# A change to a kernel

A Trainium2 kernel in raw Bass. Each change is traced through the code before it is run; then its result is given, and at the end why.

## The inputs

From the reference program:

~~~python
D_MODEL = 1024
BATCH = 1
SEQ = 256
DEPTH = 1
CHUNK = 64
N_META = 16
Q_BLOCK = 128
EPS = 1e-6
GLA_HEADS = 4
GLA_DK = 64
GLA_DV = 128
GLA_GATE_RANK = 16
GLA_TAU = 16.0
GLA_QK = GLA_HEADS * GLA_DK
GLA_VW = GLA_HEADS * GLA_DV
MLA_HEADS = 4
MLA_Q_RANK = 256
MLA_KV_RANK = 128
MLA_NOPE = 128
MLA_ROPE = 64
MLA_V = 128
MLA_OUT = MLA_HEADS * MLA_V
ROPE_BASE = 10000.0
D_MIX = GLA_VW + MLA_OUT
IN_WIDTHS = (GLA_QK, GLA_QK, GLA_VW, GLA_VW, GLA_GATE_RANK, MLA_Q_RANK, MLA_KV_RANK, MLA_ROPE)
D_IN = sum(IN_WIDTHS)
N_GROUPS = 8
EXPERTS_PER_GROUP = 8
N_EXPERTS = N_GROUPS * EXPERTS_PER_GROUP
TOP_K = 2
D_EXPERT = 512
MOE_BLOCK = 128
DEPTH_2 = 2
N_MEM = 256
N_MIXERS = 2
D_MIX_2 = D_MODEL
XA_HEADS = 4
XA_HEAD_DIM = D_MODEL // 16
D_XA = XA_HEADS * XA_HEAD_DIM
D_TOK = D_MIX_2 - D_XA
CONV_WIDTH = 3
ML_HEADS = 4
ML_HEAD_DIM = D_TOK // ML_HEADS
ML_CHUNK = 64
QK_CONV_WIDTH = 4
D_FF = 256 * int(math.ceil(8 * D_MODEL / 3 / 256))
LN_EPS = 1e-5
def setup_inputs(seed=0):
    out = dict(first_inputs(seed))
    for name, value in second_inputs(seed + 1).items():
        if name != "x":
            out[name + "_2"] = value
    return out
def setup_inputs(seed=0):
    import zlib
    import numpy as np
    out = dict(_drawn_inputs(seed))
    spreads = {}
    factors = {'gla_out_norm': 17.936,
     'mla_q_norm': 5.203,
     'mla_kv_norm': 6.314,
     'router_group_b': 33.719,
     'router_expert_b': 21.985,
     'head_norm_g_2': 29.938,
     'gla_b_a': 3.688,
     'ffn_norm': 7.242}
    for name, (base, spread) in spreads.items():
        noise = np.random.default_rng([zlib.crc32(name.encode()), seed]).standard_normal(out[name].shape)
        drawn = base * np.exp(spread * noise) if base else spread * noise
        out[name] = __import__('jax').numpy.asarray(drawn.astype(out[name].dtype))
    for name, factor in factors.items():
        out[name] = (out[name] * factor).astype(out[name].dtype)
    return out
~~~

## The kernel

This version passes the check below. Parts that the changes do not touch are left out, as marked.

~~~python
import numpy as np
from contextlib import ExitStack
import concourse.bass as bass
from concourse import mybir
F32 = mybir.dt.float32
I32 = mybir.dt.int32
ALU = mybir.AluOpType
ACT = mybir.ActivationFunctionType
AX = mybir.AxisListType
P = 128
D = 1024
KD = D // P
S = 256
TT = S // P
META = 16
L = S + META
# ... lines 17 to 23 left out
MH, NOPE, ROPE, MV = 4, 128, 64, 128
# ... lines 25 to 31 left out
QUAD = P // SLOT
# ... lines 33 to 38 left out
SLOTS = 8
XCHUNKS = 3 * NE
XH, XD = 4, 64
NM = 256
# ... lines 43 to 45 left out
FC = 256
NFC = FF // FC
ALPHA = 4.0 ** 0.25
CW, QW = 3, 4
class Chain:
    def __init__(self, sem):
        self.sem, self.n = sem, 0
# ... lines 53 to 56 left out
    def mark(self, ins):
        self.n += 1
        ins.then_inc(self.sem, 1)
        return self.n
# ... lines 61 to 94 left out
class Front:
    def __init__(self, K, M, E, Y):
        self.K, self.M, self.E, self.Y, self.nc, self.ps, self.dram = K, M, E, Y, K.nc, K.ps, K.dram
        sem = K.sem
# ... lines 99 to 105 left out
    def sync(self, sp):
        K, M, Y, ld, dram = self.K, self.M, self.Y, self.ld, self.dram
# ... lines 108 to 124 left out
        for half in range(2):
            lo = half * ROPE
# ... lines 127 to 162 left out
    def tensor(self, pe):
        K, M, Y, ps, ld = self.K, self.M, self.Y, self.ps, self.ld
        uS = M.uT
        us = M.uT[:, :, META:L]
        def group(o, lhs, rhs):
            for k in range(KD):
                i = pe.matmul(o, lhs(k), rhs(k), start=(k == 0), stop=(k == KD - 1))
            return i
# ... lines 171 to 274 left out
        for n, (b, lo) in enumerate(((3, 0), (3, S), (0, 0), (0, S))):
# ... lines 276 to 285 left out
        def scores(qt, bank, n):
            for hh in range(MH):
                b, lo = bank(hh)
# ... lines 289 to 397 left out
        Y, ps = self.Y, self.ps
# ... lines 399 to 413 left out
        K, M, ps = self.K, self.M, self.ps
# ... lines 415 to 417 left out
        K, M, Y, ps, ld, dram = self.K, self.M, self.Y, self.ps, self.ld, self.dram
# ... lines 419 to 438 left out
        for dst, src in small:
# ... lines 440 to 540 left out
        K, ps = self.K, self.ps
# ... lines 542 to 549 left out
    def vector(self, v):
        K, M, ps, ld = self.K, self.M, self.ps, self.ld
# ... lines 552 to 635 left out
        def highest(n, src):
            v.wait_ge(self.mla, MLA["s0"] + n)
            c(v.tensor_reduce(M.mx[:, 2 * n:2 * n + 2], src, AX.X, ALU.max))
            v.tensor_scalar(M.mx[:, 2 * n:2 * n + 2], M.mx[:, 2 * n:2 * n + 2], -SCALE, None, ALU.mult).then_inc(self.v_mla, 1)
# ... lines 640 to 737 left out
        K, M = self.K, self.M
        at = [M.gtm[:, 0:2 * TT * NE // (RANKS - 1) + 1, :].rearrange("p e r -> p (e r)")[:, n * TT * NE:(n + 1) * TT * NE]
              .rearrange("p (t e) -> p t e", t=TT) for n in range(2)]
        for n, mark in enumerate((M.x1, M.x2)):
# ... lines 742 to 747 left out
        K, M, ps = self.K, self.M, self.ps
# ... lines 749 to 765 left out
        K, M, ps = self.K, self.M, self.ps
# ... lines 767 to 769 left out
        K, M = self.K, self.M
# ... lines 771 to 787 left out
        K.pc(g, g.affine_select(out=K.earlier[:, :], in_=K.ones[:, :], compare_op=ALU.is_gt, fill=0.0, base=0, pattern=[[1, P]],
                                channel_multiplier=-1))
# ... lines 790 to 823 left out
class Experts:
    def __init__(self, K, E, N, X, front):
        sem = K.sem
        self.front = front
        self.K, self.E, self.N, self.X, self.nc, self.ps = K, E, N, X, K.nc, K.ps
        self.spent = sem("e_spent")
# ... lines 830 to 846 left out
    def sync(self, sp):
        K, E = self.K, self.E
        src = [K.dram["expert_w_" + kind][0].rearrange("e (p k) n -> e p (k n)", p=P) for kind in ("gate", "up", "down")]
        for c in range(SLOTS, XCHUNKS):
            if c == 3 * QUAD * OVER_AT:
                used = self.over(sp)
# ... lines 853 to 864 left out
            dst = E.W[:, c % SLOTS, :]
# ... lines 866 to 879 left out
            else:
                sp.wait_ge(self.spent, c - SLOTS + 1)
                dst = dst.rearrange("p (e k n) -> p e k n", e=QUAD, k=2)
                for k in range(2):
                    sp.dma_start(dst[:, :, k, :], expert_chunk(K, c)[:, :, k, :]).then_inc(self.half[c % QUAD] if k else E.arrived[c % SLOTS], 16)
    def tensor(self, pe):
        K, E, N, ps = self.K, self.E, self.N, self.ps
        def gather(sem=None):
# ... lines 888 to 917 left out
        def out_of_slice(c, m, f2):
# ... lines 919 to 927 left out
            i.then_inc(self.spent, 1)
# ... lines 929 to 953 left out
        def wait_chunk(c):
            pe.wait_ge(E.arrived[c % SLOTS], 16 * (c // SLOTS + 1 + 2 * (c >= SLOTS)))
# ... lines 956 to 959 left out
        for q in range(QUADS):
# ... lines 961 to 964 left out
            into(0, at % SLOTS, q % 2, 2 * q + 1, first=(q == 0), within=(lambda: mixing(0)) if q == 0 else None).then_inc(self.spent, QUAD)
# ... lines 966 to 977 left out
            into(1, (at + QUAD) % SLOTS, q % 2, first=(q == 0)).then_inc(self.spent, QUAD)
# ... lines 979 to 981 left out
            if q < QUADS - 1:
                wait_four(at + 2 * QUAD)
                out_of((at + 2 * QUAD) % SLOTS).then_inc(self.spent, QUAD)
# ... lines 985 to 1002 left out
            if q == OVER_AT - 1:
                x = q % 2
                used = self.over(pe)
# ... lines 1006 to 1023 left out
    def scalar(self, a):
        K, E, N, ps, dram = self.K, self.E, self.N, self.ps, self.K.dram
# ... lines 1026 to 1031 left out
        for q in range(QUADS):
            at = 3 * QUAD * q
            a.wait_ge(self.spent, at + QUAD)
# ... lines 1035 to 1046 left out
            if q == 4:
                a.wait_ge(self.ln_mm, 1)
                a.activation(N.lnT[:, :], ps[:, 7, 0:170], ACT.Copy).then_inc(self.ln_out, 1)
            a.wait_ge(self.h_mm, q + 1)
            a.activation(E.hT[:, :, :], ps[:, 0, :].rearrange("p (f n) -> p f n", f=4), ACT.Copy).then_inc(self.h_out, 1)
# ... lines 1052 to 1055 left out
            a.wait_ge(self.spent, at + 3 * QUAD)
            a.activation(E.y[:, :], ps[:, 2:4, :].rearrange("p b n -> p (b n)"), ACT.Copy).then_inc(self.y_out, 1)
            if q == OVER_AT - 1:
                x = q % 2
                used = self.over(a)
                with a.Fori(0, OVER_QUADS) as o:
                    with a.If(used > o * QUAD):
# ... lines 1063 to 1067 left out
                        a.activation(E.hT[:, :, :], ps[:, 0, :].rearrange("p (f n) -> p f n", f=4), ACT.Copy).then_inc(self.o_h_out, 1)
                        a.wait_ge(self.o_done, o + 1)
                        a.wait_ge(self.o_mix_out, o + 1)
                        a.activation(E.y[:, :], ps[:, 2:4, :].rearrange("p b n -> p (b n)"), ACT.Copy).then_inc(self.o_y, 1)
    def last_tail(self, a):
        K, E, N, ps = self.K, self.E, self.N, self.ps
        for m in range(2):
            cols = slice(m * 512, (m + 1) * 512)
            a.wait_ge(self.spent, XCHUNKS - 2 + 2 * m)
            a.activation(E.y[:, cols], ps[:, 2 + m, :], ACT.Copy).then_inc(self.y_out, 1)
# ... lines 1078 to 1085 left out
    def vector(self, v):
        K, E, N, ps = self.K, self.E, self.N, self.ps
# ... lines 1088 to 1101 left out
        def choose(q):
# ... lines 1103 to 1118 left out
            v.tensor_tensor(E.mix[:, :, :], E.one[:, 0, :, :], E.one[:, 1, :, :], ALU.add).then_inc(self.mixed, 1)
# ... lines 1120 to 1127 left out
        for q in range(QUADS):
# ... lines 1129 to 1134 left out
            v.wait_ge(self.spent, at + 2 * QUAD)
# ... lines 1136 to 1148 left out
            if q == OVER_AT - 1:
                x = q % 2
                used = self.over(v)
# ... lines 1152 to 1170 left out
RING = 8
FPOS = 3 * NFC
AT_CONV = FPOS
AT_FFN = [0, FPOS + 14, 2 * FPOS + 14, 3 * FPOS + 31]
AT_LSTM = 3 * FPOS + 14
CHUNKS = 4 * FPOS + 31
SUMS = 5
TAIL = 3
# ... lines 1179 to 1184 stand in the diff
def sum_before(n, x):
    order = [(m, y) for m in range(4) for y in range(FPOS)]
    for m, y in reversed(order[:order.index((n, x))]):
        if sum_slot(m, y) == sum_slot(n, x):
            return m, y
def whole(K, M, E, N, X, Y, out):
    nc, ps, sem, dram, h = K.nc, K.ps, K.sem, K.dram, K.h
    names = ("spent", "used", "sum", "post", "hsum", "tx", "lone", "kept", "act", "hid", "bank", "mv", "root", "zn", "turned", "xt_v", "xt_a", "rows", "stored",
             "ld_lstm")
# ... lines 1194 to 1200 stand in the diff
    moe = Experts(K, E, N, X, front)
    W = X.ring
    wg = [dram["ffn_w_gate_2"][n // 2, n % 2].rearrange("(k p) n -> p k n", p=P) for n in range(4)]
# ... lines 1204 to 1210 left out
    OUT_K = [3, 0, 1, 2]
    E, QE = CW - 1, QW - 1
    SC = XD ** -0.5
    w8 = lambda i: W[:, i % RING, :].rearrange("p (k c) -> p k c", k=KD)
# ... lines 1215 to 1217 left out
    rowg = lambda j: dram["final_norm"] if j == 0 else dram["ln_g_2"][(j - 1) // 3, (j - 1) % 3]
    rowb = lambda j: dram["ln_b_2"][(j - 1) // 3, (j - 1) % 3]
    gT = lambda j, k: N.lnT[:, 8 * j + k:8 * j + k + 1]
# ... lines 1221 to 1226 stand in the diff
        @block.sync
        def _(sp):
            def load(i, dst, src):
                if i >= RING:
                    sp.wait_ge(s["spent"], i - RING + 1)
                elif i == 0:
                    sp.wait_ge(moe.spent, XCHUNKS - QUAD)
                sp.dma_start(dst, src).then_inc(arrived[i % RING], 16)
# ... lines 1235 to 1258 left out
            for t in range(TT):
                for m in range(2):
                    sp.wait_ge(s["rows"], 6 * TT + 2 * t + m + 1)
# ... lines 1262 to 1264 left out
        def _(pe):
# ... lines 1266 to 1281 left out
            def ffn(n, j):
                at, t0, t1 = AT_FFN[n], slice(0, P), slice(P, S)
                def product(c, p):
                    bank, lo = GU[p]
                    bank += 4 if c % 2 == 0 else 0
                    for which in range(2):
                        i = at + 2 * c + which
                        w, m = w8(i), N.sums[:, sum_slot(n, 2 * c + which), :, :].rearrange("p j (k f) -> p j k f", k=4)
                        for k in range(4):
                            a, b = {1: (w[:, k, 0:P], N.xT[:, k, t0]), 2: (w[:, 4 + k, 0:P], N.xT[:, 4 + k, t0]),
                                    3: (m[:, 3, k, :], N.xT[:, 4 + k, t1]), 4: (w[:, 4 + k, P:FC], N.xs[:, 3, k, :]),
                                    5: (m[:, 0, k, :], N.xs[:, 0, k, :]), 6: (m[:, 1, k, :], N.xs[:, 1, k, :]),
                                    7: (m[:, 2, k, :], N.xs[:, 2, k, :])}[p]
                            mm = pe.matmul(ps[:, bank, lo + which * P:lo + (which + 1) * P], a, b, start=(k == 0), stop=(k == 3))
                        if p == 1 and which:
                            mm.then_inc(s["lone"], 1)
                        if p == 6:
                            mm.then_inc(s["used"], 1)
                        if p == 4:
                            mm.then_inc(s["spent"], 1)
                def plain(c):
# ... lines 1303 to 1316 stand in the diff
                    w, m = w2(i), N.sums[:, sum_slot(n, 2 * NFC + c), :, :]
                    a, b = {1: (N.hT[:, c, 0, :], w[:, 0, 0:512]), 2: (N.hT[:, c, 2, :], w[:, 1, 0:512]),
                            3: (N.hs[:, q, 3, :], w[:, 1, 512:D]), 4: (N.hT[:, c, 3, :], m[:, 3, :]),
                            5: (N.hs[:, q, 0, :], m[:, 0, :]), 6: (N.hs[:, q, 1, :], m[:, 1, :]), 7: (N.hs[:, q, 2, :], m[:, 2, :])}[p]
                    mm = pe.matmul(ps[:, DB[p], :], a, b, start=(c == 0), stop=(c == NFC - 1))
                    if p == 4:
                        mm.then_inc(s["spent"], 1)
                    elif c == NFC - 1:
                        mm.then_inc(s["bank"], 1)
                def wait_down(c):
                    wait_chunk(pe, at + 2 * NFC + c)
                    pe.wait_ge(s["sum"], FPOS * n + 2 * NFC + c + 1)
# ... lines 1329 to 1338 left out
                mixed(0)
                mixed(1)
# ... lines 1341 to 1352 stand in the diff
                for c in range(2, NFC - TAIL):
                    wait_down(c)
# ... lines 1355 to 1365 left out
            def group(i, bank):
                wait_chunk(pe, i)
                for f2 in range(2):
                    for k in range(KD):
                        mm = pe.matmul(ps[:, bank, f2 * S:(f2 + 1) * S], w8(i)[:, k, f2 * P:(f2 + 1) * P], N.xT[:, k, :],
                                       start=(k == 0), stop=(k == KD - 1))
                mm.then_inc(s["spent"], 1)
            def tile_group(i, bank, t):
                if t == 0:
                    wait_chunk(pe, i)
                for f2 in range(2):
                    for k in range(KD):
                        mm = pe.matmul(ps[:, bank, f2 * S + t * P:f2 * S + (t + 1) * P], w8(i)[:, k, f2 * P:(f2 + 1) * P],
                                       N.xT[:, k, t * P:(t + 1) * P], start=(k == 0), stop=(k == KD - 1))
                return mm
            def scores(layer):
                pe.wait_ge(xs["qx"], layer + 1)
                for t in range(TT):
                    for pair in range(2):
                        for par in range(2):
                            rows = slice(64 * par, 64 * (par + 1))
                            mm = pe.matmul(ps[:, 4 + 2 * t + par, pair * NM:(pair + 1) * NM], X.qx[rows, pair, t * P:(t + 1) * P],
                                           K.memk[rows, layer, pair, :], start=True, stop=True)
                mm.then_inc(xs["xs_mm"], 1)
            def turn_p(layer):
                pe.wait_ge(xs["share"], layer + 1)
# ... lines 1392 to 1395 left out
                i.then_inc(xs["xt_mm"], 1)
            def attend(layer):
                pe.wait_ge(xs["xt_out"], layer + 1)
                for m2 in range(2):
                    for m in range(2):
                        for par in range(2):
                            hh, turned = 2 * m2 + par, 2 * par + m2
                            mm = pe.matmul(ps[XD * par:XD * (par + 1), 4, m2 * S:(m2 + 1) * S], K.memv[:, layer, m, hh * XD:(hh + 1) * XD],
                                           X.xpT[:, turned::XH, m, :], start=(m == 0), stop=(m == 1))
                mm.then_inc(xs["xy_mm"], 1)
            def out_part(at, n, t, m):
                for k2 in range(2):
                    mm = pe.matmul(yb(t, m), X.mixT[:, 2 * OUT_K[n] + k2, t * P:(t + 1) * P], w2(at + n)[:, k2, m * 512:(m + 1) * 512],
                                   start=(n == 0 and k2 == 0), stop=(n == 3 and k2 == 1))
                if t == 1 and m == 1:
                    mm.then_inc(s["spent"], 1)
                elif n == 3:
                    mm.then_inc(s["bank"], 1)
            def out_memory(at, layer):
                wait_chunk(pe, at)
                pe.wait_ge(xs["xy_out"], layer + 1)
# ... lines 1417 to 1430 left out
            def conv():
                at = AT_CONV
                first_tile(1)
                tile_group(at, 0, 0)
                turn(1, 1)
                tile_group(at + 1, 1, 0)
# ... lines 1437 to 1458 stand in the diff
                out_memory(at + 10, 0)
                out_rest(at + 10, tail, 2)
            def lstm():
                at = AT_LSTM
                def gates(t):
                    for k in range(KD):
                        for f2 in range(2):
                            pe.matmul(ps[32 * f2:32 * f2 + HH, 0, t * P:(t + 1) * P], X.wgate[:, k, f2 * HH:(f2 + 1) * HH],
                                      N.xT[:, k, t * P:(t + 1) * P], start=(k == 0), stop=(k == KD - 1))
# ... lines 1468 to 1475 left out
                tile_group(at, 1, 1).then_inc(s["spent"], 1)
                tile_group(at + 1, 2, 1).then_inc(s["spent"], 1)
# ... lines 1478 to 1483 left out
                pe.wait_ge(ls["pad"], 1)
                group(at + 5, 2)
                pe.wait_ge(ls["pad"], 2)
# ... lines 1487 to 1489 left out
                for hh in range(HH):
                    mm = pe.matmul(ps[:, 6 + hh // 2, (hh % 2) * S:(hh % 2 + 1) * S], X.rowsel[:, hh, :], X.Mr[:, :],
                                   start=True, stop=True)
                mm.then_inc(ls["bc_mm"], 1)
# ... lines 1494 to 1498 left out
                def token_group(i, bank):
                    wait_chunk(pe, i)
                    for t in range(TT):
                        for k in range(KD):
                            mm = pe.matmul(ps[:, bank, t * FC:(t + 1) * FC], N.xT[:, k, t * P:(t + 1) * P], w8(i)[:, k, :],
                                           start=(k == 0), stop=(k == KD - 1))
                    mm.then_inc(s["spent"], 1)
                pe.wait_ge(ls["pad"], 3)
                token_group(at + 7, 0)
                pe.wait_ge(ls["col"], 1)
                pe.wait_ge(ls["pad"], 4)
                token_group(at + 8, 1)
                pe.wait_ge(ls["pad"], 5)
                token_group(at + 9, 2)
                PART = [(0, 1, 0), (2, 1, 64), (3, 4, 0), (5, 4, 64)]
                pe.wait_ge(ls["silu"], 6)
                pe.wait_ge(xs["xy_out"], 2)
# ... lines 1516 to 1519 left out
                for st in range(TT):
                    for hh in range(HH):
                        A = PART[hh][0]
                        pe.matmul(shared(hh, st), X.cv[:, 6 + A, st * P:(st + 1) * P], X.cv[:, A, st * P:S], start=(hh < 2), stop=False)
                for st in range(TT):
                    for hh in range(HH):
                        B, lo = PART[hh][1:]
                        mm = pe.matmul(shared(hh, st), X.cv[lo:lo + 64, 6 + B, st * P:(st + 1) * P], X.cv[lo:lo + 64, B, st * P:S],
                                       start=False, stop=(hh >= 2))
                mm.then_inc(ls["sc_mm"], 1)
                pe.wait_ge(ls["pad"], 6)
                token_group(at + 10, 3)
                pe.wait_ge(ls["pt"], 4)
                for t in range(TT):
                    for hh in range(HH):
                        o = ps[:, 4 + 2 * t + hh // 2, (hh % 2) * 256:(hh % 2) * 256 + HD + 1]
                        for st in range(t + 1):
                            mm = pe.matmul(o, X.wt[:, st, hh, t * P:(t + 1) * P], X.va[:, st, hh, :], start=(st == 0), stop=(st == t))
                mm.then_inc(ls["num_mm"], 1)
# ... lines 1539 to 1565 left out
        def _(a):
            def load_rows(j):
                a.wait_ge(s["rows"], TT * j)
# ... lines 1569 to 1578 left out
            def spread(j, t):
                a.wait_ge(s["turned"], 4 * j + 2 * t + 2)
                for k in range(4):
                    src = ps[:, turned_at(j, t) + 1, k * P:(k + 1) * P]
                    dst = N.xT[:, 4 + k, t * P:(t + 1) * P]
                    if j:
                        i = a.activation(dst, src, ACT.Identity, scale=gT(j, 4 + k), bias=bT(j, 4 + k))
                    else:
                        i = a.activation(dst, src, ACT.Copy, scale=gT(j, 4 + k))
# ... lines 1588 to 1590 left out
            def ffn(n, j, first=False):
                at = AT_FFN[n]
                if first:
                    for f2 in range(2):
                        a.dma_start(X.bg[32 * f2:32 * f2 + HH, :], dram["b_gates_2"][0, f2 * HH:(f2 + 1) * HH].unsqueeze(1)).then_inc(s["ld_lstm"], 16)
                    a.dma_start(X.hg[:, :], dram["head_norm_g_2"][0].rearrange("h d -> (h d)").partition_broadcast(P)).then_inc(s["ld_lstm"], 16)
# ... lines 1597 to 1608 stand in the diff
                    if c < NFC - 2:
                        keep(c + 2)
                    if c == 2:
                        load_rows(j + 1)
                a.wait_ge(s["bank"], BANK_AT[j + 1] + 1)
                a.activation(N.pd[:, :], ps[:, DB[1], :], ACT.Copy).then_inc(s["kept"], 1)
                warm_root()
                norm(j + 1)
            def exps(layer):
                a.wait_ge(xs["xmax"], layer + 1)
                for n in range(TT * XH):
                    a.activation(X.xp[:, n, :], ps[:, 4 + n // 2, (n % 2) * NM:(n % 2 + 1) * NM], ACT.Exp, bias=X.xmx[:, n:n + 1],
                                 scale=SC, accum_out=X.xsum[:, n:n + 1]).then_inc(xs["xp"], 1)
            def p_out(layer):
                a.wait_ge(xs["xt_mm"], layer + 1)
# ... lines 1624 to 1639 stand in the diff
                load_rows(5)
                a.wait_ge(ls["na"], 1)
                K.ac(a, a.activation(X.fe[:, :], X.fe[:, :], ACT.Exp))
# ... lines 1643 to 1645 left out
                exps(1)
                p_out(1)
                for g in range(6):
                    a.wait_ge(ls["conv"], g + 1)
                    a.activation(X.cv[:, 2 * g:2 * g + 2, :], X.cv[:, 2 * g:2 * g + 2, :], ACT.Silu).then_inc(ls["silu"], 1)
# ... lines 1651 to 1656 left out
                for n in range(3):
                    a.wait_ge(s["spent"], AT_LSTM + 11 + n)
# ... lines 1659 to 1674 left out
        def _(v):
            c = lambda i: K.vc(v, i)
            def summed(j, t, m, scale, last):
                if 2 * t + m < 3:
                    v.wait_ge(s["bank"], BANK_AT[j] + 2 * t + m + 1)
                else:
                    v.wait_ge(s["spent"], last)
# ... lines 1682 to 1686 left out
            def scaled(j, t):
                v.wait_ge(s["root"], TT * (j - 1) + t + 1)
                c(v.reciprocal(N.root[:, t:t + 1], N.root[:, t:t + 1]))
                for m in range(2):
                    hm = h[:, t, m * 512:(m + 1) * 512]
                    v.tensor_scalar(hm, hm, N.mv[:, t, 0:1], N.root[:, t:t + 1], ALU.subtract, ALU.mult).then_inc(s["zn"], 1)
            def spread(j, t):
                v.wait_ge(s["turned"], 4 * j + 2 * t + 1)
                for k in range(4):
                    src = ps[:, turned_at(j, t), k * P:(k + 1) * P]
                    dst = N.xT[:, k, t * P:(t + 1) * P]
# ... lines 1698 to 1702 left out
            def rows(j):
                v.wait_ge(moe.ld_rows, 16 if j == 0 else 16 + 32 * j)
                for t in range(TT):
                    v.wait_ge(s["turned"], 4 * j + 2 * t + 2)
                    if j:
                        c(v.tensor_tensor(h[:, t, :], h[:, t, :], N.g[:, :], ALU.mult))
                        v.tensor_tensor(h[:, t, :], h[:, t, :], N.b[:, :], ALU.add).then_inc(s["rows"], 1)
                    else:
                        v.tensor_tensor(h[:, t, :], h[:, t, :], N.g[:, :], ALU.mult).then_inc(s["rows"], 1)
# ... lines 1712 to 1720 left out
            def merged(n, j, scale, last):
                add = lambda t, m, x: K.vc.mark(v.scalar_tensor_tensor(out=h[:, t, m * 512:(m + 1) * 512], in0=x, scalar=scale,
                                                                       in1=h[:, t, m * 512:(m + 1) * 512], op0=ALU.mult, op1=ALU.add))
                after = lambda n: v.wait_ge(K.vc.sem, n)
                got = lambda n: v.wait_ge(s["bank"], BANK_AT[j] + n)
# ... lines 1726 to 1732 stand in the diff
                c(add_last(0, 0, prod(2), scale))
                stats(0, 0)
                got(3)
                u2 = both(0, N.pd[:, :], prod(6))
                got(4)
                after(u2)
                u4 = both(1, N.ud[:, 0, :], prod(5))
                y = add(1, 0, N.ud[:, 0, :])
                after(u4)
# ... lines 1742 to 1758 left out
                v.wait_ge(s["spent"], last)
# ... lines 1760 to 1770 left out
            def last_rows(t):
# ... lines 1772 to 1775 left out
                centred = [K.vc.mark(v.scalar_tensor_tensor(out=h[:, t, m], in0=h[:, t, m], scalar=N.mv[:, t, 0:1], in1=N.g[:, m],
                                                            op0=ALU.subtract, op1=ALU.mult)) for m in cols]
                for m, n in zip(cols, centred):
                    v.wait_ge(K.vc.sem, n)
                    v.scalar_tensor_tensor(out=h[:, t, m], in0=h[:, t, m], scalar=N.root[:, t:t + 1], in1=N.b[:, m],
                                           op0=ALU.mult, op1=ALU.add).then_inc(s["rows"], 1)
            def add_last(t, m, x, scale):
                hm = h[:, t, m * 512:(m + 1) * 512]
                return v.scalar_tensor_tensor(out=hm, in0=x, scalar=scale, in1=hm, op0=ALU.mult, op1=ALU.add)
            def weight_sums(n, x):
                i, before = AT_FFN[n] + x, sum_before(n, x)
# ... lines 1787 to 1793 stand in the diff
                o = N.sums[:, sum_slot(n, x), :, :]
                if x < 2 * NFC:
                    o, w = o.rearrange("p j (k f) -> p j k f", k=4), w8(i)
                    a11, a12, a21, a22 = w[:, 0:4, 0:P], w[:, 4:8, 0:P], w[:, 0:4, P:FC], w[:, 4:8, P:FC]
                    first = K.vc.mark(v.tensor_tensor(o[:, 0], a21, a22, ALU.add))
                    v.tensor_tensor(o[:, 2], a11, a21, ALU.subtract)
                    v.wait_ge(K.vc.sem, first)
                    c(v.tensor_tensor(o[:, 1], o[:, 0], a11, ALU.subtract))
                    v.tensor_tensor(o[:, 3], a12, o[:, 1], ALU.subtract).then_inc(s["sum"], 1)
                else:
                    w = w2(i)
                    b11, b12, b21, b22 = w[:, 0, 0:512], w[:, 0, 512:D], w[:, 1, 0:512], w[:, 1, 512:D]
                    first = K.vc.mark(v.tensor_tensor(o[:, 0], b12, b11, ALU.subtract))
                    v.tensor_tensor(o[:, 2], b22, b12, ALU.subtract)
# ... lines 1808 to 1814 stand in the diff
                first = K.vc.mark(v.tensor_tensor(N.xs[:, 0], b12, b11, ALU.subtract))
                v.tensor_tensor(N.xs[:, 2], b22, b12, ALU.subtract)
                v.wait_ge(K.vc.sem, first)
                c(v.tensor_tensor(N.xs[:, 1], b22, N.xs[:, 0], ALU.subtract))
                v.tensor_tensor(N.xs[:, 3], b21, N.xs[:, 1], ALU.subtract).then_inc(s["tx"], 1)
            def ffn(n, j):
                at = AT_FFN[n]
# ... lines 1822 to 1828 stand in the diff
                    base = 4 if cc % 2 == 0 else 0
# ... lines 1830 to 1836 stand in the diff
                    v.wait_ge(K.vc.sem, u2)
                    u3 = K.vc.mark(v.tensor_tensor(u(1), u(0), prod(7), ALU.add))
                    u4 = K.vc.mark(v.tensor_tensor(u(2), u(0), prod(5), ALU.add))
                    v.wait_ge(K.vc.sem, u3)
                    v.tensor_tensor(o(1, 1), u(1), prod(5), ALU.add)
                    v.wait_ge(K.vc.sem, u4)
                    v.tensor_tensor(o(0, 1), u(2), prod(3), ALU.add)
                    v.tensor_tensor(o(1, 0), u(1), prod(4), ALU.add).then_inc(s["post"], 1)
                def hidden(cc):
                    v.wait_ge(s["act"], NFC * n + cc + 1)
                    v.tensor_tensor(N.hT[:, cc, :, :], N.act[:, cc % 2, :, :], N.cb[:, cc % 2, :, 1, :], ALU.mult).then_inc(s["hid"], 1)
                def hidden_sums(cc):
                    v.wait_ge(s["hid"], NFC * n + cc + 1)
                    if cc >= 4:
                        v.wait_ge(s["spent"], at + 2 * NFC + cc - 3)
                    o, x = N.hs[:, cc % 4], N.hT[:, cc]
                    first = K.vc.mark(v.tensor_tensor(o[:, 0], x[:, 1], x[:, 3], ALU.add))
                    v.tensor_tensor(o[:, 2], x[:, 0], x[:, 1], ALU.subtract)
# ... lines 1855 to 1861 stand in the diff
                    post(cc)
                    weight_sums(n, 2 * cc + 4)
                    weight_sums(n, 2 * cc + 5)
                    hidden(cc)
                    if cc == 0:
                        rows(j)
                    if cc >= NFC - 2:
                        for m in range(2):
                            hidden_sums(2 * (cc - NFC + 2) + m)
                for cc in range(4, NFC):
                    weight_sums(n, 2 * NFC + cc)
# ... lines 1873 to 1877 left out
            def queries(layer, bank, at):
                v.wait_ge(s["spent"], at + 1)
                v.tensor_copy(X.qx[:, :, :], ps[:, bank, :].rearrange("p (j t) -> p j t", j=2)).then_inc(xs["qx"], 1)
            def highest(layer):
                v.wait_ge(xs["xs_mm"], layer + 1)
                c(v.tensor_reduce(X.xmx[:, :], ps[:, 4:8, :].rearrange("p b (n m) -> p (b n) m", n=2), AX.X, ALU.max))
                v.tensor_scalar(X.xmx[:, :], X.xmx[:, :], -SC, None, ALU.mult).then_inc(xs["xmax"], 1)
            def shares(layer):
                v.wait_ge(xs["xp"], TT * XH * (layer + 1))
                c(v.reciprocal(X.xsum[:, :], X.xsum[:, :]))
                v.tensor_tensor(X.xp[:, :, :], X.xp[:, :, :], mid(X.xsum[:, :], NM), ALU.mult).then_inc(xs["share"], 1)
            def turned_out(layer):
                v.wait_ge(xs["xy_mm"], layer + 1)
# ... lines 1891 to 1923 stand in the diff
            def lstm():
                at = AT_LSTM
                rows(4)
                queries(1, 1, at)
# ... lines 1928 to 1931 left out
                c(v.memset(X.pad[:, :, 0:QE], 0.0))
# ... lines 1933 to 1936 left out
                def padded(g):
                    v.wait_ge(s["spent"], at + 2 + g)
                    v.tensor_copy(X.pad[:, 2 * g:2 * g + 2, QE:QE + S], ps[:, (2 + g) % 4, :].rearrange("p (j t) -> p j t", j=2))\
                     .then_inc(ls["pad"], 1)
                    v.wait_ge(ls["pad"], g + 1)
# ... lines 1942 to 1949 left out
                def values(n):
                    v.wait_ge(s["spent"], at + 8 + n)
                    for t in range(TT):
                        lo = n * FC
# ... lines 1954 to 2030 left out
            v.wait_ge(moe.spent, XCHUNKS)
# ... lines 2032 to 2038 left out
            lstm()
            ffn(3, 5)
# ... lines 2041 to 2046 stand in the diff
            g.affine_select(out=X.wt[:, 1, :, P:S], in_=X.wt[:, 1, :, P:S], compare_op=ALU.is_ge, fill=0.0, base=0,
                            pattern=[[0, HH], [1, P]], channel_multiplier=-1).then_inc(ls["masked"], 1)
# ... lines 2049 to 2052 left out
def place(nc, into, prefix, at, end, **shapes):
    for name, (shape, dt) in shapes.items():
        into.tiles[name] = nc.alloc_sbuf_tensor_at(prefix + name, list(shape), dt, offset=at)
        at += -(-int(np.prod(shape[1:])) * 4 // 32) * 32
        assert at <= end, (name, at - end)
    return at
def f(*shape):
    return (shape, F32)
def network(nc, dram, out):
    K = Kit()
    K.nc, K.dram = nc, dram
    with ExitStack() as ctx:
        K.sem = lambda name: ctx.enter_context(nc.semaphore(name))
        K.vc, K.ac, K.pc = Chain(K.sem("v_chain")), Chain(K.sem("a_chain")), Chain(K.sem("p_chain"))
        K.ps = ctx.enter_context(nc.psum_tensor("banks", [P, 8, 512], F32))
        base = -(-nc.sbuf_base // 32) * 32
        size = (nc.sbuf_usable_end - base) // 128 * 128
        ctx.enter_context(nc.sbuf_tensor("arena", [P, size // 4], F32))
        end = base + size
# ... lines 2072 to 2074 left out
        at = place(nc, K, "c_", c1, end, memv=f(P, 2, TT, XH * XD))
        N, E, M, X, Y = Kit(), Kit(), Kit(), Kit(), Kit()
        at = place(nc, N, "n_", at, end, lnT=f(P, 170), stats=f(P, TT, 2, 6), mv=f(P, TT, 2), root=f(P, TT), ss=f(P, 2, TT), warm=f(P, 1))
        at = place(nc, K, "k_", at, end, gate=f(P, 2, TT), slot=f(P, 2, TT), slotq=f(P, QUADS, 2 * TT),
                   table=((1, OVER_QUADS * QUAD + 1), I32))
        work = place(nc, E, "e_", at, end, fng=f(P, KD))
        A = end - SLOTS * 16384
        T = [A + n * 16384 for n in range(SLOTS)]
# ... lines 2083 to 2085 left out
        E.arrived = [K.sem(f"e_arrived{n}") for n in range(SLOTS)]
# ... lines 2087 to 2130 left out
        place(nc, M, "r_", n0 + 2048, n0 + 4096, cnt=f(P, NE), nb=f(P, NE), ends=f(P, NE), first=f(P, 2, TT))
# ... lines 2132 to 2135 left out
        place(nc, N, "n_", A - 4096, A, g=f(P, D))
        n1 = place(nc, X, "x_", low, A, b=f(P, D))
        place(nc, X, "x_", work, low, xT=f(P, KD, S))
        xe = place(nc, X, "x_", n1, A - 4096, mixT=f(P, KD, S), qx=f(P, 2, S), space=f(P, 2, S), hole=f(P, TT * XH, P),
              og=f(P, TT, TOK), room=f(P, 6, P), xmx=f(P, TT * XH), xsum=f(P, TT * XH), wgate=f(P, KD, 2 * HH), bg=f(32 + HH, 1), hg=f(P, TOK))
        place(nc, X, "x_", xe, A - 4096, fx=f(HH, S), fe=f(HH, S),
# ... lines 2142 to 2147 stand in the diff
              rowsel=f(HH, HH, P), wt=f(P, TT, HH, S), va=f(P, TT, HH, HD + 1))
        N.xT, N.b, N.act, N.hT, N.cb, N.us, N.xs, N.ud, N.sums, N.hs, N.p1, N.pd = X.xT, X.b, X.act, X.hT, X.cb, X.us, X.xs, X.ud, X.sums, X.hs, X.p1, X.pd
        X.hh = X.pad[:, :, :].rearrange("p i t -> p (i t)")[:, 0:TT * TOK].rearrange("p (t n) -> p t n", t=TT)
        X.cg = X.wt[:, :, :, :].rearrange("p a b t -> p (a b) t")[:, 0:6, :]
        N.junk = E.one[:, :, :, :].rearrange("p n t k -> p (n t k)")
# ... lines 2153 to 2176 left out
~~~

## The check

Each version is built for the chip and then run in the instruction-level simulator with its race detector on. The run must end, and the outputs must be finite and agree with the reference within bounds. A version can fail by a data race, a semaphore race, a deadlock, NaN or inf, wrong values, a read of memory that it has not written, or a refusal by the build. The simulator fills memory that was never written with NaN and refuses most reads of bytes that still belong to an earlier tile.

## Change 1, to the kernel above

~~~diff
--- before.py
+++ after.py
@@ -1179,6 +1179,8 @@
 SUM_AT = [0, 35, 68, 105]
 BANK_AT = [0, 0, 6, 9, 15, 21, 24]
 GU = {1: (0, 0), 2: (1, 0), 4: (1, 256), 6: (2, 0), 7: (2, 256), 5: (3, 0), 3: (3, 256)}
+CU = {1: (0, 0), 2: (0, P), 6: (0, 2 * P), 5: (0, 3 * P), 7: (1, 0), 3: (1, P), 4: (1, 2 * P)}
+PLAIN, SPLIT = 2, 8
 DB = {1: 0, 2: 1, 6: 2, 5: 3, 3: 4, 7: 5, 4: 6}
 def sum_slot(n, x):
     return (SUM_AT[n] + x) % SUMS
@@ -1194,7 +1196,7 @@
     s = {n: sem("s_" + n) for n in names}
     arrived = [sem(f"s_arrived{n}") for n in range(RING)]
     xs = {n: sem("x_" + n) for n in ("qx", "xs_mm", "xmax", "xp", "xt_mm", "xt_out", "share", "xy_mm", "xy_out")}
-    cs = {n: sem("c_" + n) for n in ("gate", "pad", "b")}
+    cs = {n: sem("c_" + n) for n in ("gate", "b", "sum")}
     ls = {n: sem("l_" + n) for n in ("gates", "na", "lf", "em_in", "em", "row", "pad", "conv", "silu", "va", "og", "bc_mm", "col_mm",
                                      "col", "wt", "masked", "sc_mm", "pt", "num_mm", "hv", "hroot", "ogg", "y", "y_mm", "y_out")}
     front = Front(K, M, E, Y)
@@ -1221,6 +1223,10 @@
     bT = lambda j, k: N.lnT[:, 56 + 8 * (j - 1) + k:56 + 8 * (j - 1) + k + 1]
     cw = lambda m, j: N.lnT[:, 104 + 6 * j + m:104 + 6 * j + m + 1]
     qw = lambda m, j: N.lnT[:, 122 + 12 * j + m:122 + 12 * j + m + 1]
+    def extra(n):
+        return SPLIT if n else 0
+    def csum(n):
+        return (X.csum1 if n % 2 else X.csum0)[:, :, :].rearrange("p j (k f) -> p j k f", k=4)
     def wait_chunk(pe, i):
         pe.wait_ge(arrived[i % RING], 16 * (i // RING + 1))
     with nc.Block() as block:
@@ -1303,14 +1309,14 @@
                     wait_chunk(pe, at + 2 * c)
                     wait_chunk(pe, at + 2 * c + 1)
                     if c >= 2:
-                        pe.wait_ge(s["post"], NFC * n + c - 1)
+                        pe.wait_ge(s["post"], extra(n) + NFC * n + c - 1)
                     product(c, 1)
                     product(c, 2)
                 def mixed(c):
                     pe.wait_ge(s["sum"], FPOS * n + 2 * c + 2)
                     for p in (3, 5, 7, 6, 4):
                         if c == 0 and p == 5:
-                            pe.wait_ge(s["tx"], n + 1)
+                            pe.wait_ge(s["tx"], n + 1 + (n > 0))
                         product(c, p)
                 def down(c, p):
                     i, q = at + 2 * NFC + c, c % 4
@@ -1341,12 +1347,12 @@
                 for c in range(2, NFC):
                     plain(c)
                     mixed(c)
-                pe.wait_ge(s["post"], NFC * n + NFC - 1)
+                pe.wait_ge(s["post"], extra(n) + NFC * n + NFC - 1)
                 for c in range(2):
                     wait_down(c)
                     for p in (1, 2, 6, 5):
                         down(c, p)
-                pe.wait_ge(s["post"], NFC * n + NFC)
+                pe.wait_ge(s["post"], extra(n) + NFC * n + NFC)
                 for c in range(2):
                     for p in (3, 7, 4):
                         down(c, p)
@@ -1437,22 +1443,44 @@
                 both_tiles(1)
                 tile_group(at, 0, 1).then_inc(s["spent"], 1)
                 tile_group(at + 1, 1, 1).then_inc(s["spent"], 1)
-                group(at + 2, 2)
+                def split(n):
+                    i, base, m = at + PLAIN + n, 2 if n % 2 == 0 else 0, csum(n)
+                    w = w8(i)
+                    def product(p):
+                        b, lo = CU[p]
+                        for k in range(4):
+                            l, r = {1: (w[:, k, 0:P], N.xT[:, k, 0:P]), 2: (w[:, 4 + k, 0:P], N.xT[:, 4 + k, 0:P]),
+                                    3: (m[:, 3, k, :], N.xT[:, 4 + k, P:S]), 4: (w[:, 4 + k, P:FC], N.xs[:, 3, k, :]),
+                                    5: (m[:, 0, k, :], N.xs[:, 0, k, :]), 6: (m[:, 1, k, :], N.xs[:, 1, k, :]),
+                                    7: (m[:, 2, k, :], N.xs[:, 2, k, :])}[p]
+                            mm = pe.matmul(ps[:, base + b, lo:lo + P], l, r, start=(k == 0), stop=(k == 3))
+                        return mm
+                    wait_chunk(pe, i)
+                    if n == 1:
+                        pe.wait_ge(cs["gate"], 1)
+                    if n >= 2:
+                        pe.wait_ge(s["post"], NFC + n - 1)
+                    product(1).then_inc(s["lone"], 1)
+                    product(2)
+                    pe.wait_ge(cs["sum"], n + 1)
+                    product(3)
+                    if n == 0:
+                        pe.wait_ge(s["tx"], 2)
+                    product(5)
+                    product(7)
+                    product(6).then_inc(s["used"], 1)
+                    product(4).then_inc(s["spent"], 1)
+                split(0)
                 scores(0)
-                group(at + 3, 3)
-                group(at + 4, 0)
+                split(1)
+                split(2)
                 turn_p(0)
-                pe.wait_ge(cs["gate"], 1)
-                group(at + 5, 1)
-                pe.wait_ge(cs["pad"], 1)
-                group(at + 6, 2)
+                split(3)
+                split(4)
                 attend(0)
-                pe.wait_ge(cs["gate"], 2)
-                group(at + 7, 3)
-                pe.wait_ge(cs["pad"], 2)
-                group(at + 8, 0)
-                pe.wait_ge(cs["gate"], 3)
-                group(at + 9, 1)
+                split(5)
+                split(6)
+                split(7)
                 def tail(n, t):
                     if t == 0:
                         pe.wait_ge(cs["b"], n)
@@ -1597,12 +1625,12 @@
                     a.dma_start(X.wgate[:, :, :], wl[:, :, 4 * TOK:4 * TOK + 2 * HH]).then_inc(ls["gates"], 16)
                 def keep(c):
                     base = 4 if c % 2 == 0 else 0
-                    a.wait_ge(s["lone"], NFC * n + c + 1)
+                    a.wait_ge(s["lone"], extra(n) + NFC * n + c + 1)
                     a.activation(N.p1[:, c % 2, :, :], ps[:, base, 0:FC].rearrange("p (w t) -> p w t", w=2), ACT.Copy).then_inc(s["kept"], 1)
                 keep(0)
                 keep(1)
                 for c in range(NFC):
-                    a.wait_ge(s["post"], NFC * n + c + 1)
+                    a.wait_ge(s["post"], extra(n) + NFC * n + c + 1)
                     if c >= 2:
                         a.wait_ge(s["hid"], NFC * n + c - 1)
                     a.activation(N.act[:, c % 2, :, :], N.cb[:, c % 2, :, 0, :], ACT.Silu).then_inc(s["act"], 1)
@@ -1624,16 +1652,21 @@
                 a.activation(X.xpT[:, :, :, :].rearrange("p n m t -> p (n m t)"), ps[:, 4:8, :].rearrange("p b n -> p (b n)"),
                              ACT.Copy).then_inc(xs["xt_out"], 1)
             def conv():
-                def gate(g):
-                    a.wait_ge(s["spent"], AT_CONV + 2 * g + 2)
-                    a.activation(X.cg[:, 2 * g:2 * g + 2, :], ps[:, (1 + 2 * g) % 4, :].rearrange("p (j t) -> p j t", j=2),
-                                 ACT.Copy).then_inc(cs["gate"], 1)
+                def keep(n):
+                    a.wait_ge(s["lone"], NFC + n + 1)
+                    if n >= 2:
+                        a.wait_ge(s["post"], NFC + n - 1)
+                    a.activation(N.p1[:, n % 2, 0, :], ps[:, 2 if n % 2 == 0 else 0, 0:P], ACT.Copy).then_inc(s["kept"], 1)
+                a.wait_ge(s["spent"], AT_CONV + 2)
+                a.activation(X.cg[:, 0:2, :], ps[:, 1, :].rearrange("p (j t) -> p j t", j=2), ACT.Copy).then_inc(cs["gate"], 1)
+                keep(0)
+                exps(0)
+                keep(1)
+                keep(2)
+                p_out(0)
+                for n in range(3, 8):
+                    keep(n)
                 load_rows(2)
-                gate(0)
-                exps(0)
-                gate(1)
-                p_out(0)
-                gate(2)
                 warm_root()
                 norm(2)
             def lstm():
@@ -1726,7 +1759,7 @@
                 prod = lambda p: ps[:, DB[p], :]
                 stats = lambda t, m: v.bn_stats(N.stats[:, t, m, :], h[:, t, m * 512:(m + 1) * 512])
                 both = lambda o, x, y: K.vc.mark(v.tensor_tensor(N.ud[:, o, :], x, y, ALU.add))
-                v.wait_ge(s["kept"], (NFC + 1) * (n + 1))
+                v.wait_ge(s["kept"], extra(n) + (NFC + 1) * (n + 1))
                 x = add(0, 0, N.pd[:, :])
                 got(2)
                 after(x)
@@ -1787,7 +1820,7 @@
                 if before:
                     m, y = before
                     if y < 2 * NFC:
-                        v.wait_ge(s["used"], 2 * NFC * m + y + 1)
+                        v.wait_ge(s["used"], extra(m) + 2 * NFC * m + y + 1)
                     else:
                         v.wait_ge(s["spent"], AT_FFN[m] + y + 1)
                 wait_chunk(v, i)
@@ -1808,7 +1841,7 @@
                     v.wait_ge(K.vc.sem, first)
                     c(v.tensor_tensor(o[:, 1], b22, o[:, 0], ALU.subtract))
                     v.tensor_tensor(o[:, 3], b21, o[:, 1], ALU.subtract).then_inc(s["sum"], 1)
-            def token_sums(n, j):
+            def token_sums(j):
                 v.wait_ge(s["xt_v"], TT * (j + 1))
                 v.wait_ge(s["xt_a"], TT * (j + 1))
                 b11, b12, b21, b22 = N.xT[:, 0:4, 0:P], N.xT[:, 0:4, P:S], N.xT[:, 4:8, 0:P], N.xT[:, 4:8, P:S]
@@ -1822,7 +1855,7 @@
                 def post(cc):
                     v.wait_ge(s["spent"], at + 2 * cc + 2)
                     if n or cc:
-                        v.wait_ge(s["post"], NFC * n + cc)
+                        v.wait_ge(s["post"], extra(n) + NFC * n + cc)
                     if cc >= 2:
                         v.wait_ge(s["act"], NFC * n + cc - 1)
                         v.wait_ge(s["hid"], NFC * n + cc - 1)
@@ -1830,7 +1863,7 @@
                     prod = lambda p: ps[:, base + GU[p][0], GU[p][1]:GU[p][1] + 256].rearrange("p (w t) -> p w t", w=2)
                     u = lambda i: N.us[:, i, :, :]
                     o = lambda f2, t: N.cb[:, cc % 2, 2 * f2 + t, :, :]
-                    v.wait_ge(s["kept"], (NFC + 1) * n + cc + 1)
+                    v.wait_ge(s["kept"], extra(n) + (NFC + 1) * n + cc + 1)
                     one = N.p1[:, cc % 2, :, :]
                     u2 = K.vc.mark(v.tensor_tensor(u(0), one, prod(6), ALU.add))
                     v.tensor_tensor(o(0, 0), one, prod(2), ALU.add)
@@ -1855,7 +1888,7 @@
                     v.wait_ge(K.vc.sem, first)
                     c(v.tensor_tensor(o[:, 1], o[:, 0], x[:, 0], ALU.subtract))
                     v.tensor_tensor(o[:, 3], x[:, 2], o[:, 1], ALU.subtract).then_inc(s["hsum"], 1)
-                token_sums(n, j)
+                token_sums(j)
                 weight_sums(n, 2)
                 weight_sums(n, 3)
                 for cc in range(NFC):
@@ -1891,33 +1924,62 @@
                 v.tensor_copy(X.mixT[:, 6:8, :], ps[:, 4, :].rearrange("p (m t) -> p m t", m=2)).then_inc(xs["xy_out"], 1)
             def conv():
                 at = AT_CONV
-                rows(1)
-                c(v.memset(X.pad[:, :, 0:QE], 0.0))
-                queries(0, 0, at)
+                def post(n, dst):
+                    v.wait_ge(s["spent"], at + PLAIN + n + 1)
+                    v.wait_ge(s["kept"], NFC + 1 + n + 1)
+                    if n:
+                        v.wait_ge(s["post"], NFC + n)
+                    base = 2 if n % 2 == 0 else 0
+                    prod = lambda p: ps[:, base + CU[p][0], CU[p][1]:CU[p][1] + P]
+                    u = lambda i: N.us[:, i, 0, :]
+                    o = lambda f2, t: dst[:, f2, t * P:(t + 1) * P]
+                    one = N.p1[:, n % 2, 0, :]
+                    u2 = K.vc.mark(v.tensor_tensor(u(0), one, prod(6), ALU.add))
+                    v.tensor_tensor(o(0, 0), one, prod(2), ALU.add)
+                    v.wait_ge(K.vc.sem, u2)
+                    u3 = K.vc.mark(v.tensor_tensor(u(1), u(0), prod(7), ALU.add))
+                    u4 = K.vc.mark(v.tensor_tensor(u(2), u(0), prod(5), ALU.add))
+                    v.wait_ge(K.vc.sem, u3)
+                    v.tensor_tensor(o(1, 1), u(1), prod(5), ALU.add)
+                    v.wait_ge(K.vc.sem, u4)
+                    v.tensor_tensor(o(0, 1), u(2), prod(3), ALU.add)
+                    v.tensor_tensor(o(1, 0), u(1), prod(4), ALU.add).then_inc(s["post"], 1)
                 def product(g):
-                    v.wait_ge(cs["gate"], g + 1)
-                    v.wait_ge(s["spent"], at + 2 * g + 3)
-                    v.tensor_tensor(X.pad[:, 2 * g:2 * g + 2, E:E + S], X.cg[:, 2 * g:2 * g + 2, :],
-                                    ps[:, (2 + 2 * g) % 4, :].rearrange("p (j t) -> p j t", j=2), ALU.mult).then_inc(cs["pad"], 1)
-                    v.wait_ge(cs["pad"], g + 1)
+                    x = X.pad[:, 2 * g:2 * g + 2, E:E + S]
+                    if g == 0:
+                        v.wait_ge(cs["gate"], 1)
+                    v.wait_ge(s["post"], NFC + 2 * g + 1)
+                    c(v.tensor_tensor(x, X.cg[:, 2 * g:2 * g + 2, :], x, ALU.mult))
                     for m in (2 * g, 2 * g + 1):
                         c(v.tensor_scalar(X.cv[:, m, :], X.pad[:, m, E:E + S], cw(m, E), None, ALU.mult))
                         for q in range(E):
                             c(v.scalar_tensor_tensor(out=X.cv[:, m, :], in0=X.pad[:, m, q:q + S], scalar=cw(m, q),
                                                      in1=X.cv[:, m, :], op0=ALU.mult, op1=ALU.add))
                 def gated(g):
-                    v.wait_ge(s["spent"], at + 8 + g)
-                    v.tensor_tensor(X.mixT[:, 2 * g:2 * g + 2, :], X.cv[:, 2 * g:2 * g + 2, :],
-                                    ps[:, (3 + g) % 4, :].rearrange("p (j t) -> p j t", j=2), ALU.mult).then_inc(cs["b"], 1)
+                    x = X.mixT[:, 2 * g:2 * g + 2, :]
+                    v.wait_ge(s["post"], NFC + 6 + g)
+                    v.tensor_tensor(x, X.cv[:, 2 * g:2 * g + 2, :], x, ALU.mult).then_inc(cs["b"], 1)
+                x_at = lambda g: X.pad[:, 2 * g:2 * g + 2, E:E + S]
+                c_at = lambda g: X.cg[:, 2 * g:2 * g + 2, :]
+                b_at = lambda g: X.mixT[:, 2 * g:2 * g + 2, :]
+                c(v.memset(X.pad[:, :, 0:QE], 0.0))
+                queries(0, 0, at)
+                token_sums(1)
+                highest(0)
+                post(0, x_at(0))
                 product(0)
-                highest(0)
                 shares(0)
+                post(1, c_at(1))
+                post(2, x_at(1))
                 product(1)
+                post(3, c_at(2))
+                post(4, x_at(2))
                 product(2)
-                gated(0)
                 turned_out(0)
-                gated(1)
-                gated(2)
+                for g in range(3):
+                    post(5 + g, b_at(g))
+                    gated(g)
+                rows(1)
                 weight_sums(1, 0)
                 weight_sums(1, 1)
                 norm(2, 1.0 / ALPHA, at + 14)
@@ -2041,6 +2103,18 @@
         @block.gpsimd
         def _(g):
             front.gpsimd(g)
+            for n in range(8):
+                g.wait_ge(s["spent"], AT_CONV)
+                if n >= 2:
+                    g.wait_ge(s["used"], 2 * NFC + n - 1)
+                wait_chunk(g, AT_CONV + PLAIN + n)
+                o, w = csum(n), w8(AT_CONV + PLAIN + n)
+                a11, a12, a21, a22 = w[:, 0:4, 0:P], w[:, 4:8, 0:P], w[:, 0:4, P:FC], w[:, 4:8, P:FC]
+                first = K.pc.mark(g.tensor_tensor(o[:, 0], a21, a22, ALU.add))
+                g.tensor_tensor(o[:, 2], a11, a21, ALU.subtract)
+                g.wait_ge(K.pc.sem, first)
+                K.pc(g, g.tensor_tensor(o[:, 1], o[:, 0], a11, ALU.subtract))
+                g.tensor_tensor(o[:, 3], a12, o[:, 1], ALU.subtract).then_inc(cs["sum"], 1)
             g.wait_ge(ls["wt"], TT * HH)
             g.affine_select(out=X.wt[:, 0, :, 0:P], in_=X.wt[:, 0, :, 0:P], compare_op=ALU.is_ge, fill=0.0, base=0,
                             pattern=[[0, HH], [1, P]], channel_multiplier=-1).then_inc(ls["masked"], 1)
@@ -2142,6 +2216,8 @@
               ar=f(HH, S), Mr=f(HH, S), em=f(HH, S), col=f(P, 16), den=f(P, TT * HH, 1), hst=f(P, 8, 6), hmv=f(P, 8, 2), hrs=f(P, 8))
         place(nc, X, "x_", n1, A - 4096, act=f(P, 2, 4, P), cb=f(P, 2, 4, 2, P), us=f(P, 3, 2, P), xs=f(P, 4, 4, P), p1=f(P, 2, 2, P))
         place(nc, X, "x_", xe, A - 4096, hs=f(P, 4, 4, P))
+        place(nc, X, "x_", xe, A - 4096, csum0=f(P, 4, 512))
+        place(nc, X, "x_", T[4] + 51360, end, csum1=f(P, 4, 512))
         place(nc, X, "x_", n1 + 4096, A - 4096, ud=f(P, 3, 512), pd=f(P, 512))
         place(nc, X, "x_", T[4], end, sums=f(P, SUMS, 4, 512), hT=f(P, NFC, 4, P))
         place(nc, X, "x_", T[4], end, xp=f(P, TT * XH, NM), xpT=f(P, TT * XH, 2, P), pad=f(P, 12, S + QW - 1), cv=f(P, 12, S),
~~~

### Trace

1. The diff in order.
   - Constants: adds `CU`, `PLAIN`, `SPLIT`. `CU` puts products 1, 2, 6, 5 in bank offset 0 and 7, 3, 4 in offset 1.
   - Semaphores: `cs` loses `pad` and gains `sum`. Helpers `extra(n)` and `csum(n)` are new.
   - PE ffn: the `post` and `tx` thresholds are shifted.
   - PE conv: groups at+2 to at+9 become `split(0..7)`, on banks 2/3 and 0/1.
   - ACT ffn: the `lone` and `post` thresholds are shifted. ACT conv: three gates become one gate and eight `keep`.
   - DVE: the `kept`, `used` and `post` thresholds are shifted and `token_sums` loses an argument. Conv gains `post(n, dst)`, and `rows(1)` moves late.
   - Pool: eight rounds of weight sums into `csum0`/`csum1`.
   - Placement: `csum0` at `xe`, `csum1` at `T[4] + 51360`.

2. Semaphore totals. FF = 2816, so NFC = 11, FPOS = 33 and AT_CONV = 33. Each ffn gives 11 `lone`, 11 `post`, 12 `kept` and 22 `used`; conv adds 8 of each.
   - In ffn(1), `extra(1) = 8` gives `post` 8 + 11 + c - 1, matching 19 earlier posts.
   - Conv waits `lone >= 12 + n` and `kept >= 13 + n`, both exact.
   - `tx` reaches 1 in ffn(0), 2 in conv and 3 in ffn(1). The wait `n + 1 + (n > 0)` gives 1, 3, 4, 5.
   - The counts agree.

3. Do the Pool sums overwrite csum early? For n = 2, `g.wait_ge(s["used"], 2 * NFC + n - 1)` is 23, the first conv `used`, raised by `product(6)` of split(0). Products 3, 5 and 7 precede it, and the Trainium skill's TensorE page says matmuls complete in program order. For n = 7 the wait is 28, from split(5). Each reuse is ordered. The PE reads after `cs["sum"] >= n + 1`. The operands are all SBUF, legal for Pool.

4. Placement of csum.
   - From T[4]: xp 8192, xpT to 16384, pad 12432 padded to 12448 giving 28832, cv to 41120, rowsel 2048 to 43168, wt 8192 to 51360.
   - So `csum1` occupies 51360 to 59552, under the 65536 end, clear of cv and of cg (inside wt). It overlaps va, an lstm tile, and hT (40960 to 63488). The last ffn(0) `spent` gates the first Pool write, and ffn(1) writes hT only after the splits.
   - `csum0` lies on hs, covered by the same `spent >= 33`.

5. Do us, xs and p1 now clash with conv tiles? Offsets from n1: us 12288 to 15360, xs to 23552, p1 to 25600. mixT ends at 8192 and qx at 10240, and xmx begins at 8192 + 2048 + 2048 + 4096 + 6144 + 3072 = 25600. The overlapped tiles are hole, og and room, with og belonging to lstm. No live tile is hit.

6. Could the engines wait on each other?
   - PE: split(0), scores, split(1), split(2), turn_p, split(3), split(4), attend, split(5..7).
   - DVE: queries, token sums, highest, post(0), shares, post(1), and so on. ACT: gate, keep(0), exps, keep(1), keep(2), p_out, keep(3..7).
   - split(2) needs `post` 12, from post(0), which needs split(0) and keep(0). turn_p needs shares, after exps. split(3) needs `post` 13, from post(1), which needs keep(1). p_out needs turn_p. The last trip, split(7), needs `post` 17, from post(5), which follows turned_out and attend.
   - `load_rows(2)` needs rows(1), which comes after post(7); keep(7) is already issued. No cycle appears in the printed lines.

7. Bank handover into the splits. split(1) writes banks 0 and 1. Bank 1 was read by the gate copy, closed by `pe.wait_ge(cs["gate"], 1)`. Bank 0 was read by `queries`, closed by `qx` in scores(0), earlier on PE. Reuse two splits later waits for `post` of n - 2. Handover between whole splits is ordered.

8. Access inside one split. The PE runs `product(1).then_inc(s["lone"], 1)` and then `product(2)` with no wait between. ACT runs `a.wait_ge(s["lone"], NFC + n + 1)` and reads `ps[:, 2 if n % 2 == 0 else 0, 0:P]`. Does anything separate that read from the following PE writes?
   - For n = 0, base = 2. Product 1 fills bank 2 columns 0 to 127. ACT reads them once `lone` is 12.
   - `CU[2] = (0, P)`: product 2 writes bank 2 columns 128 to 255 on the same 128 partitions. `CU[5]` and `CU[6]` write bank 2 columns 384 to 511 and 256 to 383.
   - The waits before those products are `cs["sum"]` (Pool) and, at n = 0, `tx` (DVE token sums). Neither carries the ACT read. `kept` is awaited by DVE only, in `post`, which itself needs the split's final `spent`.
   - In the middle trip n = 3, base = 0: ACT reads bank 0 columns 0 to 127 while product 2 writes bank 0 from column 128. n = 7 is the same.

9. Does disjointness of columns close it? The Trainium skill's PSUM page says two engines on one bank and 32-partition quadrant collide even at disjoint columns, with an error and mostly wrong reads; guarding is by bank, not address. The ffn form differs: `GU` has 1 at (0, 0) and every other product in offsets 1, 2 or 3, so the bank read after `lone` receives no later write of that group. `CU` does not retain that separation. The read needs `lone`, product 2 is the next PE work, and `post` of n is not reached until both finish, so no later event orders the pair.

10. Remaining DVE reads. `post(n)` waits `spent` of the split's last matmul, so its reads of both banks follow all PE writes of that split. Each instruction takes one PSUM input, the other being `one` or `us`. X.pad columns 0:3 are zeroed under the chain before post(0) writes from column 2. `rows(1)` still precedes `norm(2)`. These are sound.

11. Weighing. Counts, placement, wait order and chunk sums hold. The fault met first is in split(0): the ACT copy of product 1 reads bank 2 while TensorE is free to write products 2, 5 and 6 into bank 2, and the pattern repeats in all eight splits. It is expected to be reported as a PSUM bank conflict; the remaining doubt is whether the check treats disjoint columns of one bank as conflicting.

Verdict before the run: it fails with a data race (chance of passing: 14 in 100).

### Result

The version failed with a data race.

~~~text
PsumBankConflict: PSUM bank conflict (core 0): Activation READ(banks) and the earlier PE WRITE(banks) both use PSUM bank 2, partitions 0-31, and nothing orders them: the earlier instruction is PE instruction #3208 and engine Activation is only synchronized with PE instructions through #3198.
Prior Instruction I-4676 :  PE Matmult out=[dt.float32@banks_set+1408:[[4096, 128], [1, 128]]] in=[dt.float32@x_xs_232_set+128:[[2048, 128], [1, 128]], dt.float32@x_csum0_235_set+128:[[2048, 128], [1, 128]]] start_tensor_calc=False stop_tensor_calc=False tile_size=(128, 128) tile_position=(0, 0) 
Current Instruction I-8257 : ACT Activation wait:S[s_lone]>=12 out=[dt.float32@x_p1_233_set:[[512, 128], [1, 128]]] in=[dt.float32@banks_set+1024:[[4096, 128], [1, 128]], 0, 1, 0] func=ActivationFunctionType.Copy  update:S[s_kept]++1
~~~

## Trying a fix

Steps 8 and 9 found it. Activation reads bank 2 at 1024 for `s_lone` 12. PE #3208 writes 1408, column 384: `CU[5]`, with `x_csum0` in split(0). Signalling after a bank's last writer closes all eight splits; no later product may enter it.

~~~diff
--- before.py
+++ after.py
@@ -1180,5 +1180,5 @@
 BANK_AT = [0, 0, 6, 9, 15, 21, 24]
 GU = {1: (0, 0), 2: (1, 0), 4: (1, 256), 6: (2, 0), 7: (2, 256), 5: (3, 0), 3: (3, 256)}
-CU = {1: (0, 0), 2: (0, P), 6: (0, 2 * P), 5: (0, 3 * P), 7: (1, 0), 3: (1, P), 4: (1, 2 * P)}
+CU = {1: (0, 0), 2: (0, P), 3: (0, 2 * P), 5: (0, 3 * P), 7: (1, 0), 6: (1, P), 4: (1, 2 * P)}
 PLAIN, SPLIT = 2, 8
 DB = {1: 0, 2: 1, 6: 2, 5: 3, 3: 4, 7: 5, 4: 6}
@@ -1461,5 +1461,5 @@
                     if n >= 2:
                         pe.wait_ge(s["post"], NFC + n - 1)
-                    product(1).then_inc(s["lone"], 1)
+                    product(1)
                     product(2)
                     pe.wait_ge(cs["sum"], n + 1)
@@ -1467,5 +1467,5 @@
                     if n == 0:
                         pe.wait_ge(s["tx"], 2)
-                    product(5)
+                    product(5).then_inc(s["lone"], 1)
                     product(7)
                     product(6).then_inc(s["used"], 1)
~~~

Products 1, 2, 3 and 5 now fill the first bank before `lone` rises; 7, 6 and 4 use only the second, and reuse waits for `post`. Counts and space are unchanged. `keep(0)` now also depends on Pool sums and `tx`, but `token_sums(1)` precedes `highest(0)` and needs nothing from `keep(0)`, so no cycle appears. The remaining risk is a hidden fault in the tail's left-out bank choices or in tile overlaps. Chance of passing: 77 in 100.

The patched version passed the check.

The run bears out the cause, and the new `CU` and the later `lone` hold as one patch, neither tested alone; the patched version was not run on a chip. It cures the fault without a new wait: the copied bank gets no later write of its split. It gives up the copy's overlap with products 2, 3 and 5. A PE wait on `kept` before product 2 would be another place to mend.

## Why change 1 failed

The deciding rule is on the Trainium skill's PSUM page: two engines conflict per bank and 32-partition quadrant, even at disjoint columns. Before the change, conv's groups each signalled `spent` on their last matmul, so no copy was released in mid-group.

A chip could be harmed too: by that page, accesses that overlap in time raise `PSUM_COLLISION` and the read mostly gets wrong data.

The trace in hindsight. The verdict before the run was right. Step 8 decided it by finding that no wait before products 2, 5 and 6 carries the ACT read; step 9 supplied the bank rule and the contrast with `GU`. The result settles the doubt in step 11: disjoint columns of one bank count as a conflict. The patched version keeps the placement, the Pool waits and the shifted counts, and passes in the simulator.

To carry over. When products are repacked into fewer PSUM banks, list for each early copy released in mid-group every later TensorE write to the same bank and 32-partition quadrant, whatever its columns. Find the wait that carries the copy back to the PE, or release the copy only after the group's last write there.
